# A change to a kernel

A Trainium2 kernel in Tile. Each change is traced through the code before it is run; then its result is given, and at the end why.

## The inputs

From the reference program:

~~~python
D_MODEL = 1024
BATCH = 1
SEQ = 1024
DEPTH = 1
DEC_BATCH = 8
DEC_SEQ = 8
PAST_LEN = 4096
PAGE_SIZE = 128
HEAD_DIM = 64
ATTN_W = D_MODEL // 2
CONV_W = D_MODEL // 4
POOL_W = D_MODEL - ATTN_W - CONV_W
MIX_W = ATTN_W + CONV_W + POOL_W
N_Q_HEADS = ATTN_W // HEAD_DIM
N_KV_HEADS = 2
Q_PER_KV = N_Q_HEADS // N_KV_HEADS
KV_W = N_KV_HEADS * HEAD_DIM
N_BRANCH = 3
CONV_HEADS = CONV_W // HEAD_DIM
CONV_K = 3
CONV_BUF = CONV_K - 1
POOL_WINDOWS = (2, 4, 8, 16)
POOL_GROUPS = len(POOL_WINDOWS)
POOL_GW = POOL_W // POOL_GROUPS
POOL_BUF = max(POOL_WINDOWS) - 1
CMP_BLOCK = 32
CMP_STRIDE = 16
SLC_BLOCK = 64
N_SLC = 16
WINDOW = 512
SLC_QBLOCK = 64
WIN_QBLOCK = 128
FFN_HIDDEN = -(-(8 * D_MODEL) // (3 * 256)) * 256
IN_WIDTHS = (ATTN_W,) + (KV_W,) * 6 + (N_Q_HEADS * N_BRANCH,) + (CONV_W,) * 3 + (POOL_W,)
IN_W = sum(IN_WIDTHS)
IN_SPLITS = tuple(np.cumsum(IN_WIDTHS)[:-1].tolist())
EPS = 1e-6
NEG = -1e30
FORCE = 1e4
ATTN_SCALE = HEAD_DIM ** -0.5
~~~

The reference program's inputs, by name, type and shape:

~~~text
x_prompt: float32 [1, 1024, 1024]
x_sample: float32 [8, 8, 1024]
cache_nsa_kv: float32 [1, 320, 128, 4, 2, 64]
state_win_kv: float32 [1, 8, 512, 2, 2, 64]
state_conv: float32 [1, 8, 2, 256]
state_pool: float32 [1, 8, 15, 256]
page_table: int32 [8, 32]
c_prompt: float32 [1, 1024]
c_sample: float32 [8, 1024]
norm_mix: float32 [1, 1024]
norm_ffn: float32 [1, 1024]
w_ada: float32 [1, 1024, 6144]
b_ada: float32 [1, 6144]
w_in: float32 [1, 1024, 2328]
w_out: float32 [1, 1024, 1024]
q_norm: float32 [1, 64]
k_norm: float32 [1, 3, 64]
cmp_pe: float32 [1, 2, 32, 64]
cmp_w1: float32 [1, 2, 2048, 64]
cmp_w2: float32 [1, 2, 64, 64]
conv_w: float32 [1, 3, 256]
conv_bias: float32 [1, 256]
pool_w: float32 [1, 4, 64, 64]
pool_scale: float32 [1, 256]
w_up: float32 [1, 1024, 5632]
w_down: float32 [1, 2816, 1024]
~~~

## The kernel

This version passes the check below. Parts that the changes do not touch are left out, as marked.

~~~python
from contextlib import ExitStack
import concourse.bass as bass
import concourse.tile as tile
from concourse import mybir
from concourse._compat import with_exitstack
F32 = mybir.dt.float32
F32R = mybir.dt.float32r
BF16 = mybir.dt.bfloat16
I32 = mybir.dt.int32
AF = mybir.ActivationFunctionType
OP = mybir.AluOpType
AX = mybir.AxisListType
PSUM = bass.MemoryType.PSUM
DRAM = bass.MemoryType.DRAM
P = 128
D = 1024
KT = D // P
SEQ = 1024
NB = 8
NT = 8
NS = NB * NT
T = SEQ + NS
CHUNKS = [(0, 384), (384, 384), (768, 320)]
HALF = 272
QUARTERS = [(HALF * c, HALF) for c in range(4)]
# ... lines 26 to 32 stand in the diff
AHEAD_W = 3
PAGES = 32
NPOOL = 320
NCMP = 255
NEG = -1e30
FORCE = 1e4
MARGIN = 1.2
AHEAD = 2000
EARLY = 3
PACE = 0.5
LATE_UNITS = 33
PINNED = ("q3",)
EPS = 1e-6
ORDER = ["q0", "q1", "q2", "q3", "ks", "kw", "kc", "vc", "cg0", "ch0", "bg0", "cg1", "ch1", "bg1", "p0", "p1"]
OUT_SHAPES = {
    "yT": (P, KT, T),
    "kcvcT": (P, 2, T),
# ... lines 50 to 57 left out
class Kernel:
    def __init__(self, ctx, tc, ins, outs):
        self.ctx, self.tc, self.nc, self.i, self.o = ctx, tc, tc.nc, ins, outs
        self.ps_ctx = None
        self.t = {"pe": 0.0, "act": 0.0, "dve": 0.0, "pool": 0.0, "dma": 0.0}
        self.table = None
        self.tasks = []
    def use(self, eng, cost, ready=0.0, table=None):
        if table is not None and table != self.table:
            self.table = table
            cost += 1.3
        self.t[eng] = max(self.t[eng], ready) + cost
        return self.t[eng]
    def spawn(self, prio, gen):
        self.tasks.append([prio if callable(prio) else lambda: prio, 0.0, gen])
    def run(self, *tasks):
        for prio, gen in tasks:
            self.spawn(prio, gen)
        while self.tasks:
            now = self.t["pe"]
            task = min((x for x in self.tasks if x[1] + MARGIN <= now), key=lambda x: x[0](), default=None)
            if task is None:
                task = min(self.tasks, key=lambda x: x[1])
                self.t["pe"] = max(now, task[1])
            try:
                task[1] = next(task[2]) or 0.0
            except StopIteration:
                self.tasks.remove(task)
    def hold(self, test):
        n = 0
        while not test():
# ... lines 89 to 93 left out
    def take(self, tag):
        f = self.free[tag]
        f.remove(min(f))
        return self.bank(tag)
    def give(self, tag, t):
        self.free[tag].append(t)
    def bank_of(self, tag):
        while not self.free[tag] or min(self.free[tag]) > self.t["pe"]:
# ... lines 102 to 117 left out
    def tr(self, out, in_, ident=None):
        self.t["pe"] += 0.11 if ident is None else 0.03
        return self.nc.tensor.transpose(out, in_, self.ident if ident is None else ident)
    def together(self, steps):
        last = steps[0]()
        for f in steps[1:]:
            with self.tc.issue_after(last.ins):
                last = f()
    def mm3(self, out, a, b, start, stop, chain=False):
        self.mm(out, a[0], b[0], start, False, chain)
        self.mm(out, a[0], b[1], False, False, chain)
        return self.mm(out, a[1], b[0], False, stop, chain)
    def evac(self, out, in_, n, ready=None):
        r = self.t["pe"] if ready is None else ready
        if max(self.t["act"], r) + 0.06 + n * 0.00083 <= max(self.t["dve"], r) + 0.07 + n * 0.00104:
            self.nc.scalar.activation(out, in_, AF.Copy)
# ... lines 134 to 136 left out
    def combine(self, out, a, b, op, n, ready=0.0, eng=None):
        cost = {"dve": 0.06 + n * 0.00107, "pool": 0.06 + n * 0.0023}
        if eng is None:
            eng = min(cost, key=lambda e: max(self.t[e], ready) + cost[e])
        (self.nc.vector if eng == "dve" else self.nc.gpsimd).tensor_tensor(out, a, b, op=op)
        return self.use(eng, cost[eng], ready) + 0.1
    def split(self, hi, lo, src, n, ready=0.0, eng="dve"):
        self.last_hi = self.nc.scalar.activation(hi, src, AF.Copy)
        r = self.use("act", 0.09 + n * 0.00084, ready)
        return self.combine(lo, src, hi.bitcast(F32), OP.subtract, n, r, eng)
    def bank(self, tag="b"):
        return self.ps.tile([P, 512], F32, name="bank", tag=tag, bufs=self.tags[tag])
    def psum_phase(self, name, tags):
        if self.ps_ctx is not None:
            self.ps_ctx.__exit__(None, None, None)
        self.ps_ctx = self.tc.tile_pool(name=name, bufs=1, space=PSUM, reuse_waits="tile")
        self.ps = self.ps_ctx.__enter__()
        self.tags = tags
        self.free = {k: [0.0] * n for k, n in tags.items()}
    def pool(self, name, side="right", **kw):
        return self.tc.tile_pool(name=name, bufs=1, side=side, reuse_waits="tile", **kw)
    def constants(self):
# ... lines 159 to 161 left out
        self.dram = self.ctx.enter_context(self.tc.tile_pool(name="dram", bufs=1, space=DRAM))
        def load(name, shape, dt=F32):
            t = c.tile(shape, dt, name="c_" + name)
            nc.gpsimd.dma_start(t, i[name])
            return t
        self.pt = c.tile([1, NB * PAGES], I32, name="pt")
        nc.sync.dma_start(self.pt, i["ptab"])
        self.load = load
# ... lines 170 to 185 left out
    def constants2(self):
        nc, c, load = self.nc, self.c, self.load
# ... lines 188 to 196 left out
        self.mod = c.tile([P, 6, KT, 9], F32, name="mod")
        self.s1 = c.tile([P, KT, 9], F32, name="s1")
        self.s2 = c.tile([P, KT, 9], F32, name="s2")
# ... lines 200 to 234 left out
    def constants3(self, c):
# ... lines 236 to 276 left out
        hi = tp.tile([P, 8], F32, name="hi")
# ... lines 278 to 281 left out
        nc.vector.tensor_scalar(hg, hi, 0.0, None, op0=OP.is_ge)
        self.hind = c.tile([P, 8], F32, name="hind")
        nc.vector.scalar_tensor_tensor(self.hind, hi, 7.0, hg, op0=OP.is_le, op1=OP.mult)
# ... lines 285 to 290 left out
    def ada_rounds(self, pool, rs, bufs, eng, tag):
        nc = self.nc
        steps = [(r, kq) for r in rs for kq in range(4)]
        W = {}
        def load(i):
            if i < len(steps):
                r, kq = steps[i]
                W[i] = []
                for g in range(4):
                    t = pool.tile([P, 2, 256], F32, name="wada", bufs=bufs)
                    self.ada_load = eng.dma_start(t, self.i["wada"][r * 4 + g, :, kq * 2:kq * 2 + 2, :])
                    W[i].append(t)
                W[i].append(self.use("dma", 2.9, self.t["pe"]) + 2.5)
            self.ada_loaded = i + 1
# ... lines 305 to 347 left out
        c0, n = CHUNKS[c]
# ... lines 349 to 375 left out
    def modulate(self, c, x, hi, lo, at):
        nc = self.nc
        c0, n = CHUNKS[c]
# ... lines 379 to 383 left out
        if np_ < n:
            r3 = lambda a: a.rearrange("p k (b t) -> p k b t", t=NT)
# ... lines 386 to 423 left out
        acc = yield from self.bank_of("b")
# ... lines 425 to 440 left out
    def gather(self, dst, name, b, p0, n, share=0):
        nc = self.nc
        E = mybir.EngineType
        for eng, et, a, m in ((nc.sync, E.SP, 0, n - share), (nc.gpsimd, E.Pool, n - share, share)):
            if m:
                _, regs = nc.values_load_multi_w_load_instructions(
# ... lines 447 to 456 left out
    def compress(self, pool, batches, ahead):
        nc = self.nc
        last = batches[-1] * 4 + 3 + ahead
# ... lines 460 to 492 left out
        src = uv.rearrange("p v (n g c) -> p v g n c", g=2, c=8)
# ... lines 494 to 504 left out
    def compress_prompt(self, pool):
        nc = self.nc
        yield from self.hold(lambda: self.cmp_done == EARLY)
        raw = self.stream_tile()
        dst = raw.rearrange("p n (v k g c) -> p v g n k c", v=2, k=KT, g=2)
        src = self.kcv[:, :, 0:SEQ].rearrange("p v (n c k q) -> p v q n k c", n=8, c=8, k=KT)
# ... lines 511 to 527 left out
    def compress_post(self, pool, b, vt, pre, r, w=256):
# ... lines 529 to 557 left out
        if b is None:
            self.tr(m[0:w, 256:256 + P], vc)
            nc.vector.tensor_copy(self.vcp, m[0:w, 256:256 + P])
            key, f = self.kcp, lambda a: a
        else:
# ... lines 563 to 566 left out
            key, f = kv[:, :, 0:P], lambda a: a.rearrange("p (h c) -> p h c", h=2)
# ... lines 568 to 579 left out
    def weights(self, pool, srcs, bufs=2, raw_bufs=2, lo_eng="dve"):
        nc = self.nc
        st = {"l": 0, "s": 0, "g": 0, "raw": {}, "hl": {}}
        def load():
            i = st["l"]
            if i < len(srcs):
                t = pool.tile([P, D], F32, name="w_raw", bufs=raw_bufs)
                nc.sync.dma_start(t, srcs[i])
                st["raw"][i] = (t, self.use("dma", 1.45, self.t["pe"]) + 2.0)
                st["l"] += 1
        def split():
            i = st["s"]
            if i < len(srcs):
                if i >= st["l"]:
                    load()
                t, at = st["raw"].pop(i)
                hi = pool.tile([P, D], F32R, name="w_hi", bufs=bufs)
                lo = pool.tile([P, D], F32R, name="w_lo", bufs=bufs)
                r = self.split(hi, lo, t, D, at, lo_eng)
                v = lambda a: a.rearrange("p (k m) -> p k m", m=P)
                st["hl"][i] = (v(hi), v(lo), r)
                st["s"] += 1
        def get():
            i = st["g"]
            if i >= st["s"]:
                split()
            st["g"] += 1
            return st["hl"].pop(i)
        return load, split, get
    def project(self, w, h, ch, n, acc=None, ks=range(KT)):
        acc = self.bank() if acc is None else acc
# ... lines 611 to 621 left out
        hi = pool.tile([P, KT, 280], F32R, name="wt_hi")
        lo = pool.tile([P, KT, 280], F32R, name="wt_lo")
        yield from self.hold(lambda: self.wt_raw)
        for half, (raw, at) in enumerate(self.wt_raw):
# ... lines 626 to 648 left out
    def head_norm(self, pool, out, acc, n, gain, tag="b", done=None):
# ... lines 650 to 703 left out
    def pooling_steps(self, pool, j):
# ... lines 705 to 711 left out
        E = L + NB * 23
# ... lines 713 to 758 left out
                y = pool.tile([P, 384], F32, name="py")
# ... lines 760 to 852 left out
        raw = pool.tile([P, 2, D], F32, name="p_raw")
        for x in range(2):
            nc.sync.dma_start(raw[:, x], self.i["wup"][j, x])
        at = self.use("dma", 2.9, self.t["pe"]) + 2.0
        src = self.up_operands(raw[:, 0], raw[:, 1])
# ... lines 858 to 874 left out
        steps = [(r, k) for r in (2, 4) for k in range(KT)]
        W = {}
        def load(i):
            if i < len(steps):
                r, k = steps[i]
                tiles = []
                for g in range(4):
                    t = pool.tile([P, 2, 256], F32, name="wada", bufs=4)
                    a = r * 4 + 2 * g
                    nc.sync.dma_start(t, self.i["wada"][a:a + 2, :, k, :].rearrange("n p f -> p n f"))
                    tiles.append(t)
                W[i] = tiles, self.use("dma", 2.9, self.t["pe"]) + 5.5
# ... lines 887 to 927 left out
        self.acc = None
# ... lines 929 to 967 left out
        Pt = pool.tile([P, 4, SEQ], F32, name="P", bufs=2)
# ... lines 969 to 1033 left out
        last = tiles[-1][0]
# ... lines 1035 to 1090 left out
    def sample_select(self, pool, p, st):
        nc = self.nc
        part = pool.tile([P, 12, P], F32, name="part", bufs=2)
        nm = pool.tile([P, 12], F32, name="nm", bufs=2)
        den = pool.tile([P, 12], F32, name="den", bufs=2)
        st.update(part=part, nm=nm, den=den)
# ... lines 1097 to 1116 left out
        for j, x in enumerate((8, 10)):
            nc.vector.tensor_tensor_reduce(out=sn[:, j], in0=S2[:, 64 * j:64 * j + 64], in1=self.m_new[:, p],
                                           scale=-1.0, scalar=3e38, op0=OP.add, op1=OP.min, accum_out=nm[:, x:x + 1])
# ... lines 1120 to 1264 left out
    def sample_combine(self, pool, st, p):
        nc = self.nc
        nm, den, part, gr = st["nm"], st["den"], st["part"], st["gr"]
# ... lines 1268 to 1344 left out
    def pair(self, x=None):
        if x is None:
            x, self.pairs = self.pairs % 4, self.pairs + 1
        return self.base.tile([P, 2, HALF], F32, name=f"pair{x}")
# ... lines 1349 to 1352 left out
    def piece(self, pool, src, ready, eng="dve", names=("w_hi", "w_lo"), bufs=9):
        hi = pool.tile([P, 512], F32R, name=names[0], bufs=bufs)
        lo = pool.tile([P, 512], F32R, name=names[1], bufs=bufs)
# ... lines 1356 to 1359 left out
        t = pool.tile([P, D], F32, name="w_raw", bufs=3)
        self.nc.sync.dma_start(t, src)
        return t, self.use("dma", 1.45, self.t["pe"]) + 2.0
    def output_projection(self, wp, pool, nt, x1, opened):
        nc = self.nc
        groups = ((0,), (1,), (2, 3))
        MIX = {(0, 3): 1, (0, 4): 1, (0, 5): 1, (0, 6): 1, (1, 2): 1, (1, 3): 1, (1, 4): 2, (1, 7): 4}
        FETCH = {(1, 0): 2, (1, 1): 2, (1, 3): 1, (1, 4): 1, (1, 5): 2}
        X = {**{(0, m): 1 for m in range(4, 8)}, (1, 5): 1, (1, 6): 1, (1, 7): 2, (2, 0): 2, (2, 1): 2}
        todo = [m for _ in groups for m in range(KT)]
        raw, ws, mx, parts = [], [], self.mix0, {}
        self.mix_hi = None
        def load():
            if todo:
                raw.append(self.weight_load(wp, self.i["wout"][todo.pop(0)]))
        def split():
            if raw:
                t, at = raw.pop(0)
                with self.tc.issue_after(self.mix_hi.ins) if self.mix_hi else ExitStack():
                    ws.append([self.piece(wp, self.halves(t[:, x * 512:x * 512 + 512]), at, None) for x in range(2)])
# ... lines 1380 to 1387 left out
        def mix(n=1):
            for _ in range(n):
                c, k0, t, at = mx.pop(0)
                with self.tc.issue_after(self.w_hi.ins) if c else ExitStack():
                    for k in range(2):
                        hi = pool.tile([P, HALF], F32R, name="mh", bufs=17)
                        lo = pool.tile([P, HALF], F32R, name="ml", bufs=17)
# ... lines 1395 to 1399 left out
        self.w_hi = self.last_hi
# ... lines 1401 to 1403 left out
        for _ in range(4):
# ... lines 1405 to 1413 left out
        for cs in groups:
            ss = {c: nt.tile([P, HALF], F32, name="n_ss", bufs=2) for c in cs}
            for m in range(KT):
                w = ws.pop(0)
                load()
                for c in cs:
# ... lines 1420 to 1422 left out
                    if c == m == 0:
                        for x, y in ((0, 0), (1, 0), (0, 1)):
                            for k in range(KT):
                                done = self.mm(acc[:, :HALF], wk[k][x], parts[c, k][y], x == y == k == 0, y == 1 and k == KT - 1)
                    else:
                        for k in range(KT):
                            done = self.mm3(acc[:, :HALF], wk[k], parts[c, k][:2], k == 0, k == KT - 1)
# ... lines 1430 to 1446 left out
        c0, n = QUARTERS[ch]
# ... lines 1448 to 1474 left out
    def operands(self, pool, nt, p, i, x1, H):
        if p:
            hi, lo = [pool.tile([P, 7, HALF], F32R, name=f"b_{x}{i}") for x in ("hi", "lo")]
            hi, lo = [[a[:, y] for y in range(7)] for a in (hi, lo)]
        else:
            if i == 0:
                self.first = [[pool.tile([P, 4, HALF], F32R, name=f"b_{x}{y}") for x in ("hi", "lo")] for y in range(7)]
            hi, lo = [[self.first[y][x][:, i] for y in range(7)] for x in range(2)]
        at = [self.h2_at[2 * p + c, i + 4 * h] for h in range(2) for c in range(2)]
# ... lines 1484 to 1486 left out
        src = {4: (B21, B11, OP.subtract), 5: (B22,), 2: (B11,), 1: (B11, B22, OP.add), 3: (B12, B22, OP.subtract),
               7: (B21, B22, OP.add), 6: (B11, B12, OP.add)}
# ... lines 1489 to 1498 left out
    def up_operands(self, ra, rb):
        A11, A12 = ra[:, 0:512], ra[:, 512:1024]
        A21, A22 = rb[:, 0:512], rb[:, 512:1024]
        return {4: (A22,), 5: (A11, A12, OP.add), 2: (A21, A22, OP.add), 1: (A11, A22, OP.add), 3: (A11,),
                7: (A12, A22, OP.subtract), 6: (A21, A11, OP.subtract)}
    def unit_weights(self, wp, n, raw, out):
        nc = self.nc
        while n not in raw:
# ... lines 1507 to 1509 left out
                parts = [wp.tile([P, 512], F32R, name=nm, bufs=9) for nm in ("w_hi", "w_lo")]
# ... lines 1511 to 1516 left out
        src = self.up_operands(ra, rb)
        for x in PRODUCTS:
            t, r = src[x][0], max(ta, tb)
            if len(src[x]) == 3:
                t = wp.tile([P, 512], F32, name="w_s", bufs=2)
                r = self.combine(t, *src[x], 512, r)
            out.append(self.piece(wp, t, r))
            yield
    def up(self, fp, j, p, W, H, step):
        nc = self.nc
        bank = {}
        g = self.pair(0 if (j, p) == (0, 1) else p + 2 * (j % 2 == 0))
        t1 = lambda name: fp.tile([P, HALF], F32, name=name, bufs=1)
        for y, x in enumerate(PRODUCTS):
            key = {4: "b", 5: "c", 2: "b", 1: "a", 3: "c", 7: "a", 6: "c"}[x]
            first = key not in bank
            yield max(W[y][2], self.op_at[p] if y == 0 else 0.0)
            if first:
                bank[key] = self.bank()
            acc = bank[key][:, :HALF]
            for i in range(4):
                w = [self.halves(a)[:, i] for a in W[y][:2]]
                self.mm3(acc, w, (H[p, i][0][y], H[p, i][1][y]), first and i == 0, i == 3, not first)
            self.products += 1
            b = bank["b"][:, :HALF]
            r = self.t["pe"]
            dve = lambda o, s, z, op: nc.vector.tensor_tensor(o, s, z, op=op)
            if x == 4:
                m4 = t1("f_m")
                nc.scalar.activation(m4, acc, AF.Copy)
                self.use("act", 0.32, r)
            elif x == 5:
                w5 = m4
                dve(w5, m4, acc, OP.subtract)
                self.use("dve", 0.35, r + 0.3)
            elif x == 1:
# ... lines 1553 to 1555 left out
            elif x == 3:
                s1 = g[:, 1]
                nc.scalar.activation(s1, acc, AF.Silu)
                self.use("act", 0.45, r, table="silu")
                dve(v, v, b, OP.subtract)
                self.use("dve", 0.35, r)
            elif x == 7:
# ... lines 1563 to 1567 left out
                dve(g[:, 0], s0, b, OP.mult)
                self.use("dve", 0.35, r)
            elif x == 6:
                dve(v, acc, v, OP.add)
                r = self.use("dve", 0.35, r)
                nc.gpsimd.tensor_tensor(g[:, 1], s1, v, op=OP.mult)
# ... lines 1574 to 1576 left out
    def down_operands(self, pool, j, p, g, r):
# ... lines 1578 to 1581 left out
        B1, B2 = self.hidden.pop((j & ~1, p)), self.hidden.pop((j | 1, p))
        T = {}
        def form(x, a, b):
            u, v = {5: ("A", 0), 6: ("A", 1), 7: ("C", 0), 4: ("C", 1)}[x]
            if v == 0:
                T[u] = pool.tile([P, 2, HALF], F32, name="f_T", bufs=2)
            T[x] = T[u][:, v]
            self.combine(T[x], a, T[b] if isinstance(b, int) else b, OP.subtract, HALF, r, "pool")
        def parts(src, x0):
            src = T[src] if isinstance(src, str) else src
            n = src.shape[1]
            if j == NH - 1 or j == NH - 2 or j < 2 and p == 0:
                dst = self.g_r[:, p, x0:x0 + n, RAW.index(j // 2)]
                if j == NH - 1 and p:
                    nc.gpsimd.dma_start(dst, src)
                else:
                    self.stores.append((self.steps + 1, dst, src))
                return
            t = self.gs.tile([P, 2, 2, HALF], F32R, name="f_s", bufs=3)
            self.split(t[:, 0:n, 0], t[:, 0:n, 1], src, n * HALF, self.t["pe"], None)
            self.stores.append((self.steps + 1, self.g_d[:, p, x0:x0 + n, j // 2], t[:, 0:n].bitcast(F32)))
        self.forming += [lambda f=f, v=v: f(*v) for f, v in (
            (form, (5, B1[:, 1], B1[:, 0])), (form, (7, B2[:, 1], B1[:, 1])), (parts, (B1[:, 0:1], 0)),
            (form, (6, B2[:, 1], 5)), (form, (4, B2[:, 0], 6)), (parts, (B2, 1)), (parts, ("A", 3)), (parts, ("C", 5)))]
        if j == NH - 1 and p:
            while self.forming:
                self.forming.pop(0)()
            self.store_hidden(self.steps + 2)
    def store_hidden(self, n):
        while self.stores and self.stores[0][0] <= n:
            self.nc.sync.dma_start(*self.stores.pop(0)[1:])
    def ffn(self, wp, fp, H, state, ahead):
# ... lines 1614 to 1616 left out
        for j, p in units:
            if not runs or runs[-1][0] != j:
                runs.append((j, []))
            runs[-1][1].append(p)
        raw = {}
        def load(n):
            if n < len(runs):
                j = runs[n][0]
                raw[n] = j if j < AHEAD_W else tuple(self.weight_load(wp, self.i["wup"][j, x]) for x in range(2))
        load(0)
        W = []
        prep = self.unit_weights(wp, 0, raw, W)
        for _ in range(7):
            next(prep)
        yield W[0][2]
        yield from self.hold(lambda: state["p0"])
        for n, (j, ps) in enumerate(runs):
            nxt = []
            load(n + 1)
            prep = self.unit_weights(wp, n + 1, raw, nxt) if n + 1 < len(runs) else self.down_first
            for z, p in enumerate(ps):
                if p:
                    yield from self.hold(lambda: state["p1"])
                last = z == len(ps) - 1
                def step(y, z=z, last=last, m=len(ps)):
                    self.steps += 1
                    self.store_hidden(self.steps)
                    if self.forming and (not last or j == NH - 1 or y % 3 == 0):
                        self.forming.pop(0)()
                    if not last:
                        if y in (2, 5):
                            next(prep, None)
                    else:
                        next(prep, None)
                        if prep is self.down_first:
                            next(prep, None)
                yield from self.up(fp, j, p, W, H, step)
                if n == len(runs) - 1 and z == 0:
                    state["close"]()
            for _ in prep if n + 1 < len(runs) else ():
                pass
# ... lines 1658 to 1784 stand in the diff
                v = t[:, n3:].rearrange("p (b t) -> p b t", t=NT)
                nc.vector.tensor_tensor(v, v, self.mod[:, 5, m, 1:9][:, :, None].to_broadcast([P, NB, NT]), op=OP.mult)
# ... lines 1787 to 1844 stand in the diff
        self.op_at = {0: 0.0, 1: 0.0}
        self.products = 0
        state = {"p0": False, "p1": False}
        H = {}
        wt_ = self.pool("wts", "left")
        wp = self.wts = wt_.__enter__()
        p0_ = self.pool("p0")
        p0 = p0_.__enter__()
        nt_ = self.pool("nt")
        nt = nt_.__enter__()
        xb_ = [self.pool(f"x1b{i}") for i in range(4)]
        xb = {}
        for i in reversed(range(4)):
            pool = xb_[i].__enter__()
            xb[i] = pool.tile([P, 2, 2, HALF], F32, name="x1b")
        xa_ = self.pool("x1a")
        xa = xa_.__enter__()
# ... lines 1862 to 1867 left out
        x1 = {"load": x_load, "at": lambda c, k: xa[c][:, k] if c < 2 else xb[k % 4][:, c - 2, k // 4]}
# ... lines 1869 to 1872 left out
            xa_.__exit__(None, None, None)
            state["p0"] = True
        self.spawn(0.5, first_pair())
        with self.pool("out", "left") as op:
            yield from self.output_projection(wp, op, nt, x1, None)
        f_ = self.pool("ffn", "left")
        fp = f_.__enter__()
        p1_ = []
        def second_pair():
            yield from self.hold(lambda: self.n2_done >= 4 and state["p0"])
            for i in range(4):
                p1_.append(self.pool(f"p1{i}", "left"))
                pool = p1_[-1].__enter__()
                yield from self.operands(pool, nt, 1, i, x1, H)
                xb_[i].__exit__(None, None, None)
            nt_.__exit__(None, None, None)
            p1_.append(self.pool("gs", "left"))
# ... lines 1890 to 1910 stand in the diff
        for _ in self.down_first:
            pass
        for q in reversed(p1_):
# ... lines 1914 to 1920 stand in the diff
        nc = self.nc
        self.rs = {}
        xs = {}
        def begin(pool, c, x):
            rs = pool.tile([P, 384], F32, name="n_rs", bufs=2)
            xs[c] = self.norm_load(c, x())
            self.spawn(0.4 + 0.1 * c, self.norm_scale(pool, c, rs, *xs[c]))
            self.spawn(0.4 + 0.1 * c, self.modulate(c, xs[c][0], h[c][0], h[c][1], self.h_at[c]))
        with self.pool("norm") as np_:
            with self.pool("ada") as ap:
                self.ada_setup(ap)
                begin(np_, 0, lambda: np_.tile([P, KT, CHUNKS[0][1]], F32, name="x0"))
                ada = self.ada_rounds(ap, (1, 0), 16, nc.sync, "b")
                t = next(ada)
                x1 = self.kv.rearrange("p v t -> p (v t)")[:, 0:KT * CHUNKS[1][1]]
                with self.tc.issue_after(self.ada_load.ins):
                    begin(np_, 1, lambda: x1.rearrange("p (k t) -> p k t", k=KT))
# ... lines 1938 to 1941 left out
            with self.pool("norm2") as n2:
                with self.tc.issue_after(self.ada_load.ins):
                    begin(n2, 2, lambda: n2.tile([P, KT, CHUNKS[2][1]], F32, name="x2"))
# ... lines 1945 to 1947 left out
    def build(self):
        nc = self.nc
        self.ada_at = {}
        self.h_at = [[0.0] * KT for _ in CHUNKS]
# ... lines 1952 to 1958 left out
        self.raw = {}
# ... lines 1960 to 1973 left out
        self.stream = st_.__enter__()
        cp_ = self.pool("cmp", "left")
        self.cp = cp = cp_.__enter__()
        kp_ = self.pool("kv")
        kp = kp_.__enter__()
# ... lines 1979 to 1982 left out
        hp = hp_.__enter__()
        h = [(hp.tile([P, KT, n], F32R, name=f"h_hi{c}"), hp.tile([P, KT, n], F32R, name=f"h_lo{c}"))
             for c, (_, n) in enumerate(CHUNKS)]
# ... lines 1986 to 1998 left out
        with self.pool("att", "left") as ap:
            self.K = [[ap.tile([P, 64 + SEQ], F32R, name=f"k{x}{j}") for x in "hl"] for j in range(2)]
            with ExitStack() as opened:
                self.run((0, self.attention(ap, kp_, opened)), (3, self.sample(opened, cp, range(EARLY, NB))))
# ... lines 2003 to 2007 left out
        self.x1_d = self.dram.tile([P, KT, T], F32, name="x1_d")
        self.g_d = self.dram.tile([P, 2, 7, NH // 2, 2, HALF], F32, name="g_d")
        self.g_r = self.dram.tile([P, 2, 7, 2, HALF], F32, name="g_r")
# ... lines 2011 to 2014 left out
        self.steps = 0
# ... lines 2016 to 2018 left out
def decoder_step(ctx: ExitStack, tc: tile.TileContext, ins, outs):
    Kernel(ctx, tc, ins, outs).build()
def layout(inp):
# ... lines 2022 to 2027 left out
    x = np.concatenate([f["x_prompt"][0], f["x_sample"].reshape(NS, D)], 0)
    d["xT"] = feat(x.T)
    cc = np.concatenate([f["c_prompt"], f["c_sample"], np.zeros((23, D), np.float32)], 0)
# ... lines 2031 to 2040 left out
    kc, vc, ks, vs, kw, vw = [w[:, 512 + P * k:512 + P * k + P] for k in range(6)]
    gates = w[:, 1280:1304]
    bg, cg, ch, pi = [w[:, 1304 + 256 * k:1560 + 256 * k] for k in range(4)]
    tiles += [ks, kw, kc, vc]
    for j in range(2):
        s = slice(P * j, P * j + P)
        tiles += [cg[:, s], ch[:, s], bg[:, s]]
    tiles += [pi[:, :P], pi[:, P:]]
    d["win"] = c(np.stack([feat(t).reshape(P, D) for t in tiles]))
# ... lines 2050 to 2053 left out
    d["wout"] = c(wo.reshape(KT, P, KT, P).transpose(2, 1, 0, 3)).reshape(KT, P, D)
    d["wup"] = c(f["w_up"][0].reshape(KT, P, 2, NH, P).transpose(3, 2, 1, 0, 4)).reshape(NH, 2, P, D)
    d["wdown"] = c(f["w_down"][0].reshape(NH, P, D))
# ... lines 2057 to 2062 left out
        u.append(np.concatenate([w1[kv, o].transpose(1, 2, 0, 3).reshape(P, 8, 64) for o in order], -1))
        pl.append(np.stack([pe[kv, o].transpose(1, 2, 0).reshape(P, 8) for o in (0, 1)], -1))
# ... lines 2065 to 2072 left out
    raw = pool[:, :, 0:2].reshape(NPOOL, 8, 8, 2, 2, 2, 64)
    raw = raw.transpose(0, 3, 6, 4, 2, 5, 1).reshape(NPOOL, P, 256)
# ... lines 2075 to 2113 left out
def kernel(**inputs):
# ... lines 2115 to 2121 left out
    ins = {k: nc.dram_tensor("in_" + k, a.shape, _mybir.dt.from_np(a.dtype), kind="ExternalInput").ap()
# ... lines 2123 to 2129 left out
~~~

## The check

Each version is built for the chip and then run in the instruction-level simulator with its race detector on. The run must end, and the outputs must be finite and agree with the reference within bounds. A version can fail by a data race, a semaphore race, a deadlock, NaN or inf, wrong values, a read of memory that it has not written, or a refusal by the build. The simulator fills memory that was never written with NaN and refuses most reads of bytes that still belong to an earlier tile. Tile gives a tile its slot at its first write; tiles of one tag take their slots in the order in which the code first writes them, while other ready work may be reordered; a deadlock over slots is found when the kernel is built.

## Change 1, to the kernel above

~~~diff
--- before.py
+++ after.py
@@ -26,7 +26,7 @@
 PRODUCTS = (4, 5, 2, 1, 3, 7, 6)
 DOWN = ((1, 2), (3, 4), (5, 6), (7, 8), (0, 9), (10,))
 RAW = (0, 10)
-DOWN_PRODUCTS = (1, 2, 6, 5, 7, 3, 4)
+DOWN_PRODUCTS = (2, 1, 6, 7, 4, 5, 3)
 STORED = {1: 0, 2: 1, 3: 2, 5: 3, 6: 4, 7: 5, 4: 6}
 HID = 2816
 NH = HID // P
@@ -1658,127 +1658,123 @@
             W = nxt
             if n == NH // 2:
                 self.tc.keep_in_program_order(self.nc.sync.dma_start(self.o["winKV"], self.i["swinKV"]))
-    def down_weights(self, group, h, pool, names, bufs, out):
-        nc = self.nc
-        src = self.i["wdown"].rearrange("(k z) p d -> z p k d", z=2)
-        ks, q = group
-        R, at = [], 0.0
-        for z in range(2):
-            t = self.wts.tile([P, D], F32, name="w_raw", bufs=3)
-            v = t[:, :q * 512].rearrange("p (k m) -> p k m", k=q)
-            nc.sync.dma_start(v, src[z][:, ks, h * 512:h * 512 + 512])
-            at = self.use("dma", 0.73 * q, self.t["pe"]) + 2.0
-            R.append(v)
-        yield
-        A11, A21, A12, A22 = [R[z][:, :, 256 * y:256 * y + 256] for z in range(2) for y in range(2)]
-        n = q * 256
-        view = lambda t: t[:, :n].rearrange("p (k m) -> p k m", k=q)
-        def combine(t, a, b, op, r):
-            if t is None:
-                t = view(self.wts.tile([P, 512], F32, name="w_s", bufs=2))
-            return t, self.combine(t, a, b, op, n, r, "pool")
-        s1, r1 = combine(None, A21, A22, OP.add, at)
-        s2, r2 = combine(None, s1, A11, OP.subtract, r1)
-        for x in (1, 2, 6, 5, 4, 7, 3):
-            t, r = {1: (A11, at), 2: (A12, at), 4: (A22, at), 6: (s2, r2)}.get(x, None) or ((s1, r1) if x == 5 else (s3, r3) if x == 7 else (s2, r2))
-            hi = pool().tile([P, 512], F32R, name=names[0], bufs=bufs)
-            lo = pool().tile([P, 512], F32R, name=names[1], bufs=bufs)
-            r = self.split(view(hi), view(lo), t, n, r)
-            out[x] = (hi, lo)
-            if x == 6:
-                _, r2 = combine(s2, A12, s2, OP.subtract, r)
-            elif x == 5:
-                s3, r3 = combine(None, A11, A21, OP.subtract, r)
-            yield
-    def down_tokens(self, pool, steps, out):
-        row = lambda e, p: 0 if (e, p) == (len(DOWN) - 2, 0) else 1 if e == len(DOWN) - 1 else None
-        raw, todo = [], [v for v in steps if row(*v[2:4]) is not None]
-        def load(n):
-            for ks, q, e, p, x in todo[:n]:
-                t = self.dp.tile([P, HALF], F32, name="g_raw", bufs=6)
-                self.nc.sync.dma_start(t, self.g_r[:, p, STORED[x], row(e, p)])
-                raw.append((t, self.use("dma", 0.37, self.t["pe"]) + 2.0))
-            del todo[:n]
-        for ks, q, e, p, x in steps:
-            if (e, p, x) == (len(DOWN) - 3, 1, DOWN_PRODUCTS[-2]):
-                load(6)
-            t = pool.tile([P, 2, 2, HALF], F32R, name="g", bufs=14)
-            if row(e, p) is None:
-                self.nc.sync.dma_start(t.bitcast(F32)[:, :q], self.g_d[:, p, STORED[x], ks])
-            else:
-                src, at = raw.pop(0)
-                if q == 2:
-                    self.nc.sync.dma_start(t.bitcast(F32)[:, 1], self.g_d[:, p, STORED[x], DOWN[e][1]])
-                self.split(t[:, 0, 0], t[:, 0, 1], src, HALF, at, None)
-                load(1)
-            out[e, p, x] = (t[:, :, 0], t[:, :, 1])
-            yield
     def down_gate(self, out, acc, m, c):
         nc = self.nc
         n = min(HALF, SEQ - c * HALF)
-        self.last_gate = nc.vector.scalar_tensor_tensor(out[:, :n], acc[:, :n], self.mod[:, 5, m, 0:1], out[:, :n],
-                                                        op0=OP.mult, op1=OP.add)
+        nc.vector.scalar_tensor_tensor(out[:, :n], acc[:, :n], self.mod[:, 5, m, 0:1], out[:, :n], op0=OP.mult, op1=OP.add)
         if n < HALF:
             nc.vector.tensor_tensor(out[:, n:], out[:, n:], acc[:, n:HALF], op=OP.add)
-        return self.use("dve", 0.35 + (0.1 if n < HALF else 0), self.t["pe"] + 0.1)
-    def down_share(self, acc, m, c):
-        nc = self.nc
+        self.use("dve", 0.35 + (0.1 if n < HALF else 0), self.t["pe"] + 0.1)
+    def down_plan(self):
+        jobs = []
+        groups = [(slice(g[0], g[-1] + 1, max(1, g[-1] - g[0])), len(g)) for g in DOWN]
+        src = self.i["wdown"].rearrange("(k z) p d -> z p k d", z=2)
+        raw, temp = {}, {}
+        self.d_w, self.d_g, self.d_n = {}, {}, 0
+        def load(tag, y, z, e):
+            ks, q = groups[e]
+            if tag == "X":
+                v = self.d_x[:, 2 * e:2 * e + q]
+            else:
+                v = self.wts.tile([P, D], F32, name="w_raw", bufs=3)[:, :q * 512].rearrange("p (k m) -> p k m", k=q)
+            self.nc.sync.dma_start(v, src[z][:, ks, y * 512:y * 512 + 512])
+            raw[tag, e] = v, self.use("dma", 0.73 * q, self.t["pe"]) + 2.0
+        def form(x, e):
+            q = groups[e][1]
+            X = self.d_x[:, 2 * e:2 * e + q] if x != 2 else None
+            if x in (2, 1, 4):
+                v, r = raw[{2: "a", 1: "X", 4: "d"}[x], e]
+            elif x == 7:
+                v, r = X, 0.0
+            else:
+                t, r = raw[{6: "c", 5: "e", 3: "f"}[x], e]
+            for z in range(q):
+                if x in (2, 1, 4, 7):
+                    w = v[:, z]
+                    at = r
+                else:
+                    w = self.wts.tile([P, 512], F32, name="w_s", bufs=2)
+                    at = self.combine(w, t[:, z], X[:, z], OP.subtract if x == 3 else OP.add, 512, r, "pool")
+                k = self.d_n % 16
+                self.d_n += 1
+                pool, names, bufs = (self.wts, ("w_hi", "w_lo"), 9) if k < 9 else (self.dp, ("d_hi", "d_lo"), 7)
+                hi, lo = [pool.tile([P, 512], F32R, name=nm, bufs=bufs) for nm in names]
+                if x == 7:
+                    self.nc.scalar.activation(hi, w, AF.Copy, scale=-1.0)
+                    at = self.use("act", 0.52, at)
+                    self.nc.vector.scalar_tensor_tensor(lo, w, -1.0, hi.bitcast(F32), op0=OP.mult, op1=OP.subtract)
+                    self.use("dve", 0.6, at)
+                else:
+                    self.split(hi, lo, w, 512, at)
+                self.d_w[x, 2 * e + z] = hi, lo
+            if x == 4:
+                self.combine(X, X, v, OP.add, 512 * q, r, "pool")
+        def update(e):
+            X = self.d_x[:, 2 * e:2 * e + groups[e][1]]
+            t, r = raw["b", e]
+            self.combine(X, t, X, OP.subtract, 512 * groups[e][1], r, "pool")
+        def tokens(f, x, p, g):
+            t = self.dg.tile([P, 3, 2, HALF], F32R, name="g", bufs=7)
+            self.nc.sync.dma_start(t.bitcast(F32), self.g_d[:, p, STORED[x], 1 + 3 * g:4 + 3 * g])
+            for j in range(3):
+                pos = 3 * g + j
+                self.d_g[f, pos if pos < 8 else 9] = t[:, j, 0], t[:, j, 1]
+        def raw_load(f, x, p):
+            t = self.pair()
+            self.nc.sync.dma_start(t, self.g_r[:, p, STORED[x]])
+            temp[f] = t, self.use("dma", 0.75, self.t["pe"]) + 2.0
+        def raw_split(f):
+            src, at = temp.pop(f)
+            t = self.dg.tile([P, 2, 2, HALF], F32R, name="g_hl", bufs=2)
+            self.split(t[:, :, 0], t[:, :, 1], src, 2 * HALF, at)
+            self.d_g[f, 8], self.d_g[f, 10] = [(t[:, z, 0], t[:, z, 1]) for z in range(2)]
+        def add(at, f, *v):
+            jobs.append((at, lambda: f(*v)))
+        for e in range(6):
+            first = (-8, -5, -3, -1, 0, 1)[e]
+            add(first - 4, load, "a", 0, 1, e)
+            add(first, form, 2, e)
+            add(4 + 2 * e, load, "X", 0, 0, e)
+            add(8 + 2 * e, form, 1, e)
+            add(16 + 2 * e, load, "b", 1, 0, e)
+            add(20 + 2 * e, update, e)
+            add(26 + 2 * e, load, "c", 1, 1, e)
+            add(30 + 2 * e, form, 6, e)
+            add(52 + 2 * e, form, 7, e)
+            add(70 + 2 * e, load, "d", 1, 1, e)
+            add(74 + 2 * e, form, 4, e)
+            add(92 + 2 * e, load, "e", 0, 0, e)
+            add(96 + 2 * e, form, 5, e)
+            add(114 + 2 * e, load, "f", 0, 1, e)
+            add(118 + 2 * e, form, 3, e)
+        self.d_phases = [(x, p) for x in DOWN_PRODUCTS for p in ((0, 1) if x != 3 else (1, 0))]
+        for f, (x, p) in enumerate(self.d_phases):
+            for g in range(3):
+                add(max(11 * f + 3 * g - 18, (-7, -6.5, -5)[g] if f == 0 else g - 2), tokens, f, x, p, g)
+            add(max(11 * f - 4, 0.1), raw_load, f, x, p)
+            add(max(11 * f, 2), raw_split, f)
+        for at, c, h in ((1, 0, 0), (6, 2, 0), (38, 1, 0), (40, 3, 0), (58, 1, 1), (60, 3, 1), (82, 0, 1), (84, 2, 1)):
+            add(at, lambda c, h: self.x1_back(c, h), c, h)
+        jobs.sort(key=lambda v: v[0])
+        self.d_jobs = jobs
+    def x1_back(self, c, h):
         n = min(HALF, SEQ - c * HALF)
-        t = self.dp.tile([P, HALF], F32, name="d_m", bufs=6)
-        self.last_share = nc.scalar.activation(t[:, :n], acc[:, :n], AF.Copy, scale=self.mod[:, 5, m, 0:1])
-        if n < HALF:
-            nc.scalar.activation(t[:, n:], acc[:, n:HALF], AF.Copy)
-        return t, self.use("act", 0.32 + (0.1 if n < HALF else 0), self.t["pe"] + 0.1)
-    def down_plan(self):
-        groups = [(slice(g[0], g[-1] + 1, max(1, g[-1] - g[0])), len(g)) for g in DOWN]
-        W, G, plan = {}, {}, []
-        tok = [(ks, q, e, p, x) for e, (ks, q) in enumerate(groups) for p in range(2) for x in DOWN_PRODUCTS]
-        self.d_tok = None
-        self.d_tok_n = 0
-        for e in range(len(groups)):
-            for h in range(2):
-                at = 14 * (4 * e - 2 + 2 * h)
-                W[e, h] = {}
-                plan.append((at + 6 if (e, h) == (0, 1) else at - 8, ("w", e, h)))
-                first, every = (14, 1.9) if (e, h) == (0, 1) else (1, 3.7)
-                plan += [(at + first + every * y, ("w", e, h)) for y in range(7)]
-            for p in range(2):
-                first, every = (1, 3) if p == 0 else (22, 3.2) if e else (28.5, 1.2)
-                plan += [(14 * (4 * e - 2) + first + every * y, ("g",)) for y in range(7)]
-        plan.sort(key=lambda v: v[0])
-        return groups, W, G, plan, tok
-    def down_step(self, d, v):
-        groups, W, G, plan, tok = d
-        if v[0] == "g":
-            self.d_tok_n += 1
-            with self.tc.issue_after(self.x_first.ins) if 7 < self.d_tok_n <= 14 else ExitStack():
-                next(self.d_tok)
-            return
-        e, h = v[1:]
-        if (e, h) not in self.d_w:
-            even = h == 0
-            self.d_w[e, h] = self.down_weights(groups[e], h, lambda: self.wts if even else self.dp,
-                                               ("w_hi", "w_lo") if even else ("d_hi", "d_lo"), 9 if even else 7, W[e, h])
-        next(self.d_w[e, h])
-    def down_run(self, d, dp):
-        nc = self.nc
-        groups, W, G, plan, tok = d
+        self.nc.sync.dma_start(self.x2[c][:, 4 * h:4 * h + 4, :n], self.x1_d[:, 4 * h:4 * h + 4, c * HALF:c * HALF + n])
+    def down_pump(self, s):
+        while self.d_jobs and self.d_jobs[0][0] <= s:
+            self.d_jobs.pop(0)[1]()
+    def down_run(self, dp):
+        nc = self.nc
         self.dp = dp
-        x2 = {}
+        x2 = self.x2 = {}
+        self.d_x = dp.tile([P, 11, 512], F32, name="d_x")
+        for c in range(4):
+            x2[c] = dp.tile([P, KT, HALF], F32, name=f"x2{c}")
         xs = dp.tile([P, KT, NS], F32, name="x2s")
-        for c in (3, 2, 0, 1):
-            x2[c] = dp.tile([P, KT, HALF], F32, name=f"x2{c}")
         n3 = SEQ - 3 * HALF
-        x1q = [(h, c) for h in range(2) for c in range(4)]
-        def x1_load():
-            for h, c in x1q[:2]:
-                n = min(HALF, SEQ - c * HALF)
-                self.x_first = nc.sync.dma_start(x2[c][:, 4 * h:4 * h + 4, :n],
-                                                 self.x1_d[:, 4 * h:4 * h + 4, c * HALF:c * HALF + n])
-            del x1q[:2]
-        x1_load()
-        slot = 0
-        last = len(groups) - 1
+        bank = {}
+        s = 0
+        self.down_pump(s)
         def done(m, c):
             t = x2[c][:, m]
             if c == 3:
@@ -1787,58 +1783,40 @@
                 nc.vector.tensor_tensor(t[:, n3:], t[:, n3:], xs[:, m], op=OP.add)
                 self.use("dve", 0.27)
             nc.sync.dma_start(self.o["yT"][:, m, c * HALF:c * HALF + HALF], t)
-        for e, (_, q) in enumerate(groups):
-            for h in range(2):
-                for p in range(2):
-                    bank, part = {}, {}
-                    if e == 1 and h == p == 0:
-                        with self.tc.issue_after(self.last_share.ins):
-                            nc.scalar.dma_start(xs, self.x1_d[:, :, SEQ:])
-                    for x in DOWN_PRODUCTS:
-                        for i in range(2):
-                            key = {2: "x", 5: "z", 3: "z"}.get(x, "y"), i
-                            new = x in (1, 2, 5)
-                            if new:
-                                bank[key] = self.bank()
-                            acc = bank[key][:, :HALF]
-                            w, g = W[e, h][x], G[e, p, x]
-                            for z in range(q):
-                                s = slice(256 * z + P * i, 256 * z + P * i + P)
-                                self.mm3(acc, (w[0][:, s], w[1][:, s]), (g[0][:, z], g[1][:, z]), new and z == 0,
-                                         z == q - 1, not new)
-                            ma, mb, c0, c1 = 4 * h + i, 4 * h + 2 + i, 2 * p, 2 * p + 1
-                            add = lambda m, c, v: self.combine(x2[c][:, m], x2[c][:, m], v[0], OP.add, HALF, v[1], "pool")
-                            if x == 1:
-                                if e == last:
-                                    self.down_gate(x2[c0][:, ma], acc, ma, c0)
-                                else:
-                                    part[i] = self.down_share(acc, ma, c0)
-                            elif x == 2:
-                                self.down_gate(x2[c0][:, ma], acc, ma, c0)
-                                if e < last:
-                                    add(ma, c0, part[i])
-                            elif x == 6:
-                                add(ma, c1, self.down_share(acc, ma, c1))
-                            elif x == 5:
-                                self.down_gate(x2[c1][:, mb], acc, mb, c1)
-                            elif x == 7:
-                                add(mb, c1, self.down_share(acc, mb, c1))
-                            elif x == 3:
-                                self.down_gate(x2[c1][:, ma], acc, ma, c1)
-                            elif x == 4:
-                                self.down_gate(x2[c0][:, mb], acc, mb, c0)
-                            if e == last and x in (2, 7, 3, 4):
-                                done(*{2: (ma, c0), 7: (mb, c1), 3: (ma, c1), 4: (mb, c0)}[x])
-                            if slot == 15:
-                                with self.tc.issue_after(self.last_gate.ins):
-                                    nc.vector.memset(x2[3][:, :, n3:], 0.0)
-                            if x == 7 and i == 0:
-                                x1_load()
-                            slot += 1
-                            while plan and plan[0][0] <= slot:
-                                with self.tc.issue_after(self.last_share.ins) if slot < 42 else ExitStack():
-                                    self.down_step(d, plan.pop(0)[1])
-                            yield 0.0
+        def out(x, p, i):
+            m, c = {2: (i, 0), 1: (i, 0), 6: (i, 1), 7: (4 + i, 1), 4: (4 + i, 0), 5: (4 + i, 1), 3: (i, 1)}[x]
+            c += 2 * p
+            self.down_gate(x2[c][:, m], bank["xyyyyzz"[(2, 1, 6, 7, 4, 5, 3).index(x)], p][i][:, :HALF], m, c)
+            if x in (1, 4, 5, 3):
+                done(m, c)
+        for f, (x, p) in enumerate(self.d_phases):
+            key = "xyyyyzz"[(2, 1, 6, 7, 4, 5, 3).index(x)], p
+            new = x in (2, 1, 5)
+            if new:
+                bank[key] = [self.bank() for _ in range(4)]
+            last = f == len(self.d_phases) - 1
+            def product(i, k):
+                w, g = self.d_w[x, k], self.d_g[f, k]
+                c = slice(P * i, P * i + P)
+                self.mm3(bank[key][i][:, :HALF], (w[0][:, c], w[1][:, c]), g, new and k == 0, k == 10, not new)
+            if last:
+                for i in range(4):
+                    for k in range(11):
+                        product(i, k)
+                    out(x, p, i)
+                    yield 0.0
+                break
+            for k in range(11):
+                for i in range(4):
+                    product(i, k)
+                s += 1
+                self.down_pump(s)
+                if f == 1 and k == 5:
+                    nc.gpsimd.memset(x2[3][:, :, n3:], 0.0)
+                    nc.scalar.dma_start(xs, self.x1_d[:, :, SEQ:])
+                yield 0.0
+            for i in range(4):
+                out(x, p, i)
     def tail(self):
         nc = self.nc
         self.h2_at = {}
@@ -1890,21 +1868,16 @@
             self.gs = p1_[-1].__enter__()
             state["p1"] = True
         self.spawn(0.5, second_pair())
-        d = self.down_plan()
-        self.d_w = {}
+        self.down_plan()
         opened = []
         def close():
             p0_.__exit__(None, None, None)
             opened.append(self.pool("down_g"))
-            self.d_tok = self.down_tokens(opened[0].__enter__(), d[4], d[2])
+            self.dg = opened[0].__enter__()
         state["close"] = close
         def down_first():
-            plan = d[3]
-            while plan and plan[0][0] <= 0:
-                n = next((n for n, v in enumerate(plan) if v[1][0] == "w" or self.d_tok), None)
-                if plan[n][0] > 0:
-                    break
-                self.down_step(d, plan.pop(n)[1])
+            for at in (-9.0, -8.0, *(0.5 * x - 7.0 for x in range(14))):
+                self.down_pump(at)
                 yield
         self.down_first = down_first()
         yield from self.ffn(wp, fp, H, state, 3)
@@ -1914,7 +1887,7 @@
             q.__exit__(None, None, None)
         f_.__exit__(None, None, None)
         with self.pool("down", "left") as dp:
-            yield from self.down_run(d, dp)
+            yield from self.down_run(dp)
         opened[0].__exit__(None, None, None)
         wt_.__exit__(None, None, None)
     def front(self, h):
~~~

### Trace

1. The hunks, in order.
 - Constants: `DOWN_PRODUCTS` becomes `(2, 1, 6, 7, 4, 5, 3)`.
 - `down_weights` and `down_tokens` go. `down_plan` becomes a sorted job list with `load`, `form`, `update`, `tokens`, `raw_load` and `raw_split`. It touches tags `w_raw`, `w_s`, `w_hi`/`w_lo`, `d_hi`/`d_lo`, `g` (7 slots), `g_hl` (2 slots), the base tiles `pair0..3`, and DRAM `g_d` and `g_r`.
 - `down_share`, `last_gate`, `last_share` and `x_first` go. `x1_back` and `down_pump` come.
 - `down_run` loops over 14 phases with four banks per key. `d_x` is new in `dp`.
 - `tail`: `self.dg` is the `down_g` pool, and `down_first` pumps -9.0, -8.0, then -7.0 to -0.5.

2. Weight algebra. The old code has 1: A11, 2: A12, 4: A22, 6: A21+A22-A11, 5: A21+A22, 7: A11-A21, 3: A12-s2. In the new loads, `"a", 0, 1` is A12 (y=0, z=1), X is A11, b is A21, c and d are A22, e is A11, f is A12. `update` makes X = A21-A11. Form 6 adds A22, giving s2. Form 7 uses `scale=-1.0`, giving A11-A21, and its lo is -w-hi. Form 4 splits A22 and then adds it to X, so X = s2. Form 5 is A11+s2 = A21+A22, and form 3 is A12-s2. All agree, and the times 8, 20, 30, 52, 74, 96, 118 (+2e) keep X in the right state.

3. Output algebra. The old sums are (ma,c0)=M1+M2, (ma,c1)=M1+M6+M5+M3, (mb,c1)=M1+M6+M7+M5, (mb,c0)=M1+M6+M7+M4. The new y bank runs 1, 6, 7, 4 and is gated out at each stage; z runs 5, 3; x holds 2. `out` adds the same sums, and `done` comes at 1, 4, 5, 3, the last contribution each time. Closed by the `out` map.

4. Do the PSUM banks fit? x0 and x1 take four each, y0 and y1 the next eight, z0 and z1 the last eight. Eight are live at once, each group in its own bank. The first y0 write follows `out(2,0)`, and z0 follows `out(4,0)`. Eight 2 KiB banks exist per partition (the Trainium skill, PSUM — Partial Sum Buffer). The tag's `bufs` in the tail is in a line left out, so only this much closes.

5. Do the weight slots deadlock? `d_n` runs modulo 16: 9 in `wts`, 7 in `dp`. Form 1 for group e at step 8+2e takes numbers 11+2e and 12+2e, reusing positions 2e-5 and 2e-4 of x=2. Position 2e-4 is last read in phase 1, emitted at s=12+2e-4=8+2e, just before the pump. A middle case, form 6 with e=5 at 40, reuses positions 5 and 6 of x=1; position 6 is read in phase 3 at s=33+7=40. The 22-step period repeats this. Numbers 9 and up need `self.dp`; number 9 comes at job time 0, pumped after `self.dp = dp`. Closed.

6. Hand-over from `ffn`: the two early pumps in z=0 take a0, a1 and form 2 of e=0, with no use of `dg`. `close()` then sets `self.dg`, and tokens begin at -7. `w_hi` has 9 slots, 7 held by the last unit; form e=0 takes the two spare, and e=1 at -5 comes once early products are emitted. `w_raw` has 3: a3 at -5 replaces a0, already formed at -8; a5 at -3 is appended after form e=2 at -3. Closed.

7. `g` slots: tile 3f+g reuses the one seven earlier. For g=1 that is (f-2, 0), last read at 11f-19, and the job is at 11f-15. For g=0 it is (f-3, 2), last read near 11f-23, and the job is at 11f-18. For g=2 it is (f-2, 1), read by 11f-16, job 11f-12. `g_hl` at 11f follows the end of phase f-1, with two slots. Closed.

8. Token indices. `1 + 3 * g:4 + 3 * g` gives k 1-3, 4-6, 7-9, at positions 0-2, 3-5, 6, 7, 9. The weight positions from `DOWN` are 1..8 at 0..7, k=0 at 8, k=9 at 9, k=10 at 10. `raw_split` fills 8 and 10 from rows 0 and 1 of `g_r`, and `RAW = (0, 10)` agrees. The indices match.

9. Who writes every row of `g_r` that `raw_load` reads? The read is `self.g_r[:, p, STORED[x]]`, both rows, for both p, since `d_phases` holds every x with p=0 and p=1. The writer in `parts` is guarded by `if j == NH - 1 or j == NH - 2 or j < 2 and p == 0:`. `and` binds tighter than `or`, so:
 - p=0, j in 0, 1: row 0 written.
 - p=0 or 1, j in 20, 21: row 1 written.
 - p=1, j in 0, 1: the guard is false, so the block goes to `self.g_d[:, p, x0:x0 + n, j // 2]`, index 0.

 Thus `g_r[:, 1, :, 0]` has no writer in the printed code. The removed `row(e, p)` gave 0 only for `(len(DOWN) - 2, 0)`; for p=1 the old path took k=0 from `g_d` through `ks = slice(0, 10, 9)`. The new tokens start at index 1, so `g_d[:, 1, :, 0]` is stored and never read. The diff leaves `parts` alone.

10. Could the missing row be supplied elsewhere? `g_r` is made in `build` as a fresh DRAM tile; no printed line fills it otherwise. The first bad access is f=1, (x=2, p=1): `raw_load` at time 11-4 = 7 copies row 0 into a pair tile, `raw_split` at 11 splits it into `d_g[1, 8]`, and the k=8 matmuls of phase 1 consume it. This occurs for all seven p=1 phases on every schedule.

11. x2 loads: c=0,h=0 at 1 and c=2,h=0 at 6 precede the gates at 11 and 22; c=1,h=0 at 38 and c=3,h=0 at 40 precede 55 and 66; c=1,h=1 at 58 and c=3,h=1 at 60 precede 77 and 88; c=0,h=1 at 82 and c=2,h=1 at 84 precede 99 and 110. The memset of `x2[3][:, :, n3:]` in phase 1 covers columns 208 to 271 before the (6,1) gate. A GpSimd write to SBUF is legal. Closed.

12. Space. `dp` was 34816+2048+28672+6528+6528 = 78592 bytes per partition and is now 22528+34816+2048+28672 = 88064. `down_g` was 60928 and is now 45696+8704 = 54400. The net growth is 2944 bytes; the total cannot be formed from the printed lines.

13. Weighing. Algebra, slots and indices close. The certain fault is the read of `g_r[:, 1, :, 0]`, k=0 for p=1, which the producer puts in `g_d`. Build-time faults over slots or space are possible only through lines left out. The simulated run is expected to stop on, or flag, the read of unwritten DRAM; NaN reaching the outputs is the consequence of that same read.

Verdict before the run: it reads memory that it has not written, or goes out of bounds (chance of passing: 4 in 100).

### Result

The version produced NaN or inf.

~~~text
NonfiniteError: g_r_10597 has 34816 nan elements, 50%
~~~

## Trying a fix

Step 9 found this fault: `g_r[:, 1, :, 0]` has no writer. The 34816 NaN are 128 * 272, one plane; 50% fits one `raw_load` of `[P, 2, HALF]`, 69632 elements with row 1 good. The producer's guard must send `j < 2` of both `p` to `g_r`, as the new reader expects.

~~~diff
--- before.py
+++ after.py
@@ -1591,5 +1591,5 @@
             src = T[src] if isinstance(src, str) else src
             n = src.shape[1]
-            if j == NH - 1 or j == NH - 2 or j < 2 and p == 0:
+            if j == NH - 1 or j == NH - 2 or j < 2:
                 dst = self.g_r[:, p, x0:x0 + n, RAW.index(j // 2)]
                 if j == NH - 1 and p:
~~~

`RAW.index(0)` is 0, so all seven planes of row 0 get written for `p` = 1, and index 0 of `g_d` is no longer needed by any reader. The new risk is that `B1`, `B2` and the `f_T` tiles must live until a store one step later. One `forming` entry at most goes per step, and `store_hidden` runs before it, so reuse should follow the store. Space is unchanged. A hidden fault in left-out lines remains possible. Chance of passing: 78 in 100.

The patched version passed the check.

The passing run confirms the guard as the fault; the patched version was not run on a chip. The patch cures it and keeps the new reader whole; only the early split of the p=1 block goes. Index 0 of `g_d` is now allocated but unused. The forecast's "One `forming` entry at most goes per step" is false for the last unit, where `while self.forming:` empties the list; the stores of `j < 2` come earlier.

## Why change 1 failed

The deciding rule comes from the code: `and` binds tighter than `or` in the guard of `parts`, so row 0 of `g_r` belonged to p=0 alone. In the passing kernel `row(e, p)` gave 0 only for `(len(DOWN) - 2, 0)`, so p=1 took k=0 from `g_d` with `ks`. A chip would be harmed: row 0 of `g_r` for p=1 would hold whatever DRAM held, and the k=8 products would add it to the p=1 outputs (not run).

The trace in hindsight. The real cause was reached: steps 9 and 10 decided it, and step 13 already tied NaN to that read.

Step 5 is false where it says form 6 with e=5 "reuses positions 5 and 6 of x=1". `DOWN[5]` is `(10,)`, so one tile, number 32, is made, reusing number 16, position 5 of x=1; phase 3 reads it at s=39, before the job at 40, so the conclusion stands. Its general line for form 1, "takes numbers 11+2e and 12+2e", has the same slip at e=5, where number 21 alone is made. "Numbers 9 and up need `self.dp`" is also too wide: the test is on `self.d_n % 16`, so numbers 16 to 24, for example, go to `self.wts`. The first number that needs `self.dp` is still 9, so that conclusion stands too.

Steps 4 and 12 rested on left-out lines (the bank tag's `bufs`, the space total); the patched version passes with the same banks and pools, which settles those doubts for the check. No second fault showed.

To carry over. When a consumer is rewritten to read a scratch tensor uniformly, evaluate the unchanged producer's guard for every (p, row) pair the new slice covers, and check that any removed special case in the old reader was not the thing matching that guard.
